# A change to a kernel

A Trainium2 kernel in Tile. Each change is traced through the code before it is run; then its result is given, and at the end why.

## The inputs

From the reference program:

~~~python
D_MODEL = 1024
BATCH = 1
SEQ = 128
DEPTH = 2
DEC_BATCH = 1
DEC_SEQ = 512
PAST_LEN = 128
GRID_W = 64
N_DIRS = 2
D_A = D_MODEL // 4
RW_HEAD = 64
H_A = D_A // RW_HEAD
LORA_W = 64
LORA_A = 64
LORA_G = 128
D_B = D_MODEL // 2
DIFF_DH = 64
H_B = D_B // (2 * DIFF_DH)
D_C = D_MODEL // 4
HY_ORDER = 2
HY_DIRS = 2
HY_BANDS = 16
HY_EMB = 1 + 2 * HY_BANDS
HY_FFN = 64
HY_TARGET = 1e-2
HY_SHORT_PCT = 0.3
HY_LONG_PCT = 1.5
D_FF = 4 * D_MODEL
ROPE_BASE = 10000.0
Q_BLOCK = 128
RMS_EPS = 1e-6
GN_EPS = 64e-5
COL_SIZES = (3 * D_A, 2 * LORA_W, 2 * LORA_A, LORA_G, D_B, D_B, D_B, 3 * D_C)
IN_COLS = sum(COL_SIZES)
kernel_name = 'hybrid_rwkv7_diffattn_hyena_dit_step'
_first_inputs = setup_inputs
_narrow_inputs = setup_inputs
~~~

The reference program's inputs, by name, type and shape:

~~~text
x_prompt: float32 [1, 128, 1024]
x_sample: float32 [1, 512, 1024]
state_rwkv: float32 [1, 2, 2, 4, 64, 64]
cache_k: float32 [1, 2, 128, 4, 2, 64]
cache_v: float32 [1, 2, 128, 4, 128]
c: float32 [1, 1024]
c_ctx: float32 [1024]
w_mod: float32 [2, 1024, 6144]
b_mod: float32 [2, 6144]
g_mix_pre: float32 [2, 1024]
g_mix_post: float32 [2, 1024]
g_ffn_pre: float32 [2, 1024]
g_ffn_post: float32 [2, 1024]
w_in: float32 [2, 1024, 3456]
rwkv_conv: float32 [2, 3, 768]
rwkv_w0: float32 [2, 2, 256]
rwkv_w2: float32 [2, 2, 64, 256]
rwkv_a0: float32 [2, 2, 256]
rwkv_a2: float32 [2, 2, 64, 256]
rwkv_g2: float32 [2, 128, 256]
rwkv_kk: float32 [2, 256]
rwkv_ka: float32 [2, 256]
rwkv_rk: float32 [2, 4, 64]
rwkv_ln_w: float32 [2, 256]
rwkv_ln_b: float32 [2, 256]
diff_lq1: float32 [2, 64]
diff_lk1: float32 [2, 64]
diff_lq2: float32 [2, 64]
diff_lk2: float32 [2, 64]
diff_subln: float32 [2, 128]
hy_conv_w: float32 [2, 3, 768]
hy_conv_b: float32 [2, 768]
hy_w1: float32 [2, 33, 64]
hy_b1: float32 [2, 64]
hy_freq: float32 [2, 64]
hy_w2: float32 [2, 64, 64]
hy_b2: float32 [2, 64]
hy_w3: float32 [2, 64, 1024]
hy_decay: float32 [2, 256]
hy_bias: float32 [2, 2, 256]
w_out: float32 [2, 1024, 1024]
w_ff1: float32 [2, 1024, 4096]
w_ff2: float32 [2, 4096, 1024]
~~~

## The kernel

This version passes the check below. Parts that the changes do not touch are left out, as marked.

~~~python
import math
from contextlib import ExitStack
import numpy as np
import concourse.bass as bass
import concourse.tile as tile
from concourse import mybir
F32 = mybir.dt.float32
F32R = mybir.dt.float32r
F16 = mybir.dt.float16
AF = mybir.ActivationFunctionType
ALU = mybir.AluOpType
AX = mybir.AxisListType
PSUM = bass.MemoryType.PSUM
P = 128
NL = 2
TL = 512
TC = 128
T = TL + TC
NT = T // P
D = 1024
KD = D // P
CW = math.exp(-0.5)
MAGIC = 1.5 * 2.0 ** 23
TWO_PI_HI = 6.28125
TWO_PI_LO = 2.0 * math.pi - 6.28125
V_GMP, V_GFP, V_RCONV, V_W0, V_A0, V_KK, V_KA, V_RK, V_LNW, V_LNB = 0, 8, 16, 34, 38, 42, 44, 46, 48, 50
V_HCONV, V_HCB, V_HBIAS, V_SUBLN, V_B1, V_FREQ, V_B2 = 52, 70, 76, 80, 81, 82, 83
NV = 84
def _round12(x):
    m, e = np.frexp(np.asarray(x, np.float64))
    return np.ldexp(np.rint(m * 4096.0) / 4096.0, e)
def _hl(c):
    h = _round12(c)
    return h.astype(np.float32), _round12(c - h).astype(np.float32)
def _consts():
# ... lines 36 to 41 left out
    tt, ss = s, t
# ... lines 43 to 64 left out
    cs = np.stack([np.tile(np.cos(ang), (2, 1)), np.tile(np.sin(ang) * sgn, (2, 1))], 1)
# ... lines 66 to 69 left out
        tl = np.linspace(0.0, 1.0, L, dtype=f32)[:, None]
# ... lines 71 to 87 left out
    def pack(ms):
        out = []
        for m in ms:
            h, l = _hl(m)
            for q in (h, l):
                out.append(q.reshape(-1, P, q.shape[1]).transpose(1, 0, 2).reshape(P, -1))
        return np.ascontiguousarray(np.stack(out, 1).reshape(P, -1))
# ... lines 95 to 99 left out
class Net:
    def __init__(self, ctx, tc, I, O, dbg=None, nl=NL):
        self.ctx, self.tc, self.nc, self.I, self.O = ctx, tc, tc.nc, I, O
        self.dbg = dbg or {}
        self.nl = nl
        self.n = 0
        self.rr = self.nff = 0
    def psum(self, c, **kw):
        for nm, n in kw.items():
            self.n += 1
            setattr(self, nm, c.enter_context(self.tc.tile_pool(name=f"{nm}_{self.n}", bufs=n, space=PSUM,
                                                                reuse_waits="tile")))
    def sb(self, c, name, bufs, side=None):
        self.n += 1
        kw = {} if side is None else {"side": side}
        return c.enter_context(self.tc.tile_pool(name=f"{name}_{self.n}", bufs=bufs, reuse_waits="tile", **kw))
    def t(self, pool, shape, dt=F32, tag=None, nm=None, bufs=None):
        self.n += 1
        nm = nm or tag
        kw = {} if bufs is None else {"bufs": bufs}
        return pool.tile(shape, dt, name=f"{nm}_{self.n}", tag=tag, **kw)
    def split(self, h, l, src, he="v", le="v"):
        self.copy(he, h, src)
        eng = {"v": self.nc.vector, "g": self.nc.gpsimd}[le]
        eng.tensor_tensor(out=l, in0=src, in1=h.bitcast(F32), op=ALU.subtract)
    def copy(self, e, out, in_):
        if e == "a":
            self.nc.scalar.copy(out, in_)
        elif e == "v":
            self.nc.vector.tensor_copy(out, in_)
        else:
            self.nc.gpsimd.tensor_copy(out, in_)
    def pairA(self, dt, nm):
        x = self.t(self.pA, [P, 2, T], dt, "A", nm)
        return x[:, 0], x[:, 1]
    def pb2(self, nm="b2"):
        return self.t(self.b2, [P, 2, 512], F32, "b2", nm)
    def phz(self, nm="hz"):
        return self.t(self.hz, [P, 2, 512], F32, "hz", nm)
    def pb1(self, nm="b1"):
        return self.t(self.b1, [P, 512], F32, "b1", nm)
    def pc1(self, nm="c1"):
        return self.t(self.c1, [P, 512], F32, "c1", nm)
    def tr(self, out, in_):
        self.nc.tensor.transpose(out, in_, self.ident)
    def mm3(self, out, a, b, first, last):
        nc = self.nc
        nc.tensor.matmul(out, a[0], b[0], start=first, stop=False)
        nc.tensor.matmul(out, a[0], b[1], start=False, stop=False)
        nc.tensor.matmul(out, a[1], b[0], start=False, stop=last)
    def hl_tiles(self, pool):
        if pool is None:
            return self.t(self.pwh, [P, 1024], F32R, "wh"), self.t(self.pwl, [P, 1024], F32R, "wl")
        return tuple(self.t(pool, [P, 1024], F32R, tg) for tg in ("sh", "sl"))
    def load_w(self, src, pool=None):
        nc = self.nc
        r = self.t(self.pwr, [P, 1024], F32, "wr")
        nc.sync.dma_start(r, src)
        h, l = self.hl_tiles(pool)
        self.rr += 1
        self.split(h, l, r, he="a" if self.rr % 2 else "v", le="g" if self.rr % 3 == 0 else "v")
        return h, l
    def col(self, i, n=1, p0=0, p1=P):
        return self.vec[p0:p1, i:i + n]
    def setup(self):
        nc, tc, ctx, I = self.nc, self.tc, self.ctx, self.I
        ep = lambda *a, **k: ctx.enter_context(tc.tile_pool(*a, **k))
        self.pc = ep(name="const", bufs=1)
        self.pl = ep(name="layer", bufs=2)
        self.pwr, self.pwh, self.pwl = ep(name="wr", bufs=3), ep(name="wh", bufs=2), ep(name="wl", bufs=2)
        self.pA = ep(name="A", bufs=8)
# ... lines 171 to 173 left out
        def cload(name, shape, dt=F32):
            x = self.t(pc, shape, dt, name)
            (nc.sync if dt == F32 else nc.gpsimd).dma_start(x, I["k_" + name])
            return x
# ... lines 178 to 201 left out
        nc, I = self.nc, self.I
        pl = self.pl
# ... lines 204 to 229 left out
        nc, I = self.nc, self.I
        ps = self.t(self.pm, [P, 512], F32, self.pmtag, "psmod")
# ... lines 232 to 258 left out
    def mt(self, pool, nm):
        return self.t(pool, [P, T], F32, "S", nm)[:, :512]
    def mod_cols(self, rows, js):
        ps = self.t(self.pm, [P, 512], F32, self.pmtag, "pscol")
        for a, j in enumerate(js):
            for q in range(4):
                o = (a * 4 + q) * 2
                self.nc.tensor.matmul(ps[:, o:o + 2], rows[:, q * P:(q + 1) * P], self.i2[:, j], start=True, stop=True)
        return ps[:, :16].rearrange("p (k c) -> p k c", c=2)
    def mod_scale(self, ps, gi, nm, vec):
        g = self.t(self.pl, [P, KD, 2], F32, nm)
        self.nc.vector.scalar_tensor_tensor(out=g, in0=ps, scalar=1.0,
                                            in1=vec[:, gi:gi + 8].unsqueeze(2).to_broadcast([P, KD, 2]),
                                            op0=ALU.add, op1=ALU.mult)
        return g
    def mod_shift(self, ps, nm):
        s = self.t(self.pl, [P, KD, 2], F32, nm)
        self.nc.vector.tensor_copy(s, ps)
        return s
    def mod_rows(self, rows, js):
        d = self.t(self.pd, [2, 1024], F32, f"grow{self.n}")
        for a, j in enumerate(js):
            self.nc.sync.dma_start(d[:, a * 512:a * 512 + 512], rows[32 * j:32 * j + 2])
        return d
    def mod_gate(self, d, pool):
        out = []
        for c in range(2):
            g = self.t(pool, [P, 1024], F32, f"gate{c}", bufs=1)
            self.nc.sync.dma_start(g, d[c:c + 1].partition_broadcast(P))
            out.append(g.rearrange("p (a b) -> p a b", a=2))
        return out
    def mods(self, l, pool):
        rs = []
        yield from self.mod_group(l, 0, pool, rs)
        self.S1 = self.mod_shift(self.mod_cols(rs[0], (0, 1)), "S1")
        self.G1 = self.mod_scale(self.mod_cols(rs[0], (2, 3)), V_GMP, "G1", self.vecs[l])
        yield
    def mods_late(self, l, pool, out):
        rs = []
        yield from self.mod_group(l, 1, pool, rs)
        d1 = self.mod_rows(rs[0], (0, 1))
        S2 = self.mod_shift(self.mod_cols(rs[0], (2, 3)), "S2")
        yield
        yield from self.mod_group(l, 2, pool, rs)
        G2 = self.mod_scale(self.mod_cols(rs[1], (0, 1)), V_GFP, "G2", self.vecs[l])
        d2 = self.mod_rows(rs[1], (2, 3))
        out += [d1, S2, G2, d2]
        yield
        if l + 1 < self.nl:
            yield from self.mods(l + 1, pool)
    def rstd(self, pool, ss, n, eps, shape, nm="rstd"):
        r = self.t(pool, shape, F32, nm + "m")
        self.nc.gpsimd.tensor_scalar(out=r, in0=ss, scalar1=1.0 / n, scalar2=eps, op0=ALU.mult, op1=ALU.add)
        o = self.t(pool, shape, F32, nm)
        self.nc.gpsimd.tensor_tensor(out=o, in0=r, in1=self.mhalf[:shape[0]].to_broadcast(shape), op=ALU.pow)
        return o
    def denseA(self, src, act, apart=False):
        h, l = self.load_w(src)
        ps = self.pb2("psA")
        def mm(k, i, a, b, hf):
            self.nc.tensor.matmul(ps[:, hf, :320], (h, l)[a][:, k * P:(k + 1) * P],
                                  act[b][k][:, hf * 320:hf * 320 + 320],
                                  start=k == 0 and i == 0, stop=k == KD - 1 and i == 2)
        parts = ((0, 0, 0), (1, 0, 1), (2, 1, 0))
        if apart:
            for hf in range(2):
                for k in range(KD):
                    for p in parts:
                        mm(k, *p, hf)
        else:
            for k in range(KD):
                for p in parts:
                    for hf in range(2):
                        mm(k, *p, hf)
        return ps[:, :, :320]
    def denseB(self, pss, srcs, act, order=None, need=None):
        n = len(srcs)
        order = order or range(n)
        for q, i in enumerate(order):
            for k in (2 * i, 2 * i + 1) if need else ():
                need(k)
            w = self.load_w(srcs[i])
            for j in range(NT):
                self.pairs(pss[j], w, act, i, j, q == 0, q == n - 1)
    def pairs(self, ps, w, act, i, j, first, last):
        for kk in range(2):
            k = 2 * i + kk
            a = (act[0][k][:, j * P:(j + 1) * P], act[1][k][:, j * P:(j + 1) * P])
            b = (w[0][:, kk * 512:kk * 512 + 512], w[1][:, kk * 512:kk * 512 + 512])
            self.mm3(ps, a, b, first and kk == 0, last and kk == 1)
    def five(self):
        return [self.pc1("psB") for _ in range(NT)]
    def dense_apart(self, ws, act):
        n = len(ws)
        for j in range(NT):
            ps = self.pc1("psD")
            for i in range(n):
                self.pairs(ps, ws[i], act, i, j, i == 0, i == n - 1)
            yield j, ps
    def ff_load(self, sa, px):
        w = {"raw": self.t(self.pwr, [P, 1024], F32, "wr", "ffa")}
        self.nc.sync.dma_start(w["raw"], sa)
        self.ff_split(w, w["raw"], ("B11", "B21"), px)
        return w
    def ff_split(self, w, x, nm, px):
        h, l = self.hl_tiles(None if self.nff % 2 else px)
        self.nff += 1
        self.split(h, l, x, "a", "v")
        for i, n in enumerate(nm):
            w[n] = (h[:, i * 512:i * 512 + 512], l[:, i * 512:i * 512 + 512])
    def ff_load_rest(self, w, sb, px):
        nc = self.nc
        a = w["raw"]
        b, t = (self.t(self.pwr, [P, 1024], F32, "wr", nm) for nm in ("ffb", "fft"))
        nc.sync.dma_start(b, sb)
        t4 = self.t(px, [P, 512], F32, "x4r", bufs=1)
        lo, hi = slice(0, 512), slice(512, 1024)
        sub = lambda o, x, y: nc.gpsimd.tensor_tensor(out=o, in0=x, in1=y, op=ALU.subtract)
        sub(t[:, hi], b[:, hi], b[:, lo])
        sub(b[:, lo], b[:, lo], a[:, lo])
        sub(t[:, lo], b[:, hi], b[:, lo])
        sub(t4, t[:, lo], a[:, hi])
        self.ff_split(w, b, ("T1", "B22"), px)
        self.ff_split(w, t, ("T2", "T3"), px)
        x = self.t(px, [P, 2, 512], F32R, "x4", bufs=1)
        self.split(x[:, 0], x[:, 1], t4, "a", "v")
        w["T4"] = (x[:, 0], x[:, 1])
    def ff_prod(self, w, a):
        ps = self.pc1("psF")[:, :320]
        for i in range(4):
            self.mm3(ps, [x[:, i * P:i * P + P] for x in w], a[i], i == 0, i == 3)
        return ps
    def ff_pair(self, w, A, tmp, out, early=False):
        nc = self.nc
        r = self.t(tmp, [P, 2, 2, 320], F32, "ym", "ffr")
        c11, c21, c12, c22 = r[:, 0, 0], r[:, 0, 1], r[:, 1, 0], r[:, 1, 1]
        add = lambda o, a, b, e=nc.vector, op=ALU.add: e.tensor_tensor(out=o, in0=a, in1=b, op=op)
        nc.scalar.copy(c12, self.ff_prod(w["B11"], A["A11"]))
        yield
        add(c11, c12, self.ff_prod(w["B21"], A["A12"]))
        yield
        if early:
            nc.scalar.activation(c21, self.ff_prod(w["T4"], A["A22"]), AF.Copy, scale=-1.0)
        nc.scalar.copy(c22, self.ff_prod(w["T1"], A["S1"]))
        add(c12, c12, self.ff_prod(w["T2"], A["S2"]))
        if early:
            add(c21, c21, c12, nc.gpsimd)
        p7 = self.ff_prod(w["T3"], A["S3"])
        add(c21, c21 if early else c12, p7)
        add(c12, c12, c22, nc.gpsimd)
        add(c22, c12, p7)
        add(c12, c12, self.ff_prod(w["B22"], A["S4"]))
        if not early:
            add(c21, c21, self.ff_prod(w["T4"], A["A22"]), op=ALU.subtract)
        for i, (h, l) in enumerate(out):
            x = r[:, i].rearrange("p a t -> p (a t)")
            nc.vector.scalar_tensor_tensor(out=x, in0=x, scalar=0.0, in1=x, op0=ALU.max, op1=ALU.mult)
            self.split(h, l, x, "a", "v")
        yield
    def ff_first(self, ys):
        A = {"A11": [], "A12": []}
        for y in ys:
            x = self.t(self.pA, [P, 2, 2, 320], F32R, "A", "ffA")
            self.split(x[:, 0], x[:, 1], y[:, :, :320], "a", "v")
            for b in range(2):
                A[("A11", "A12")[b]].append((x[:, 0, b], x[:, 1, b]))
        return A
    def ff_rest(self, ys, A, pool, tmp, parts):
        nc = self.nc
        v, g = nc.vector, nc.gpsimd
        tt = lambda e, o, a, b, op=ALU.subtract: e.tensor_tensor(out=o, in0=a, in1=b, op=op)
        for n in ("A22", "S1", "S2", "S3", "S4"):
            A[n] = []
        ts = {}
        for c0, c1, ks in parts:
            c = slice(c0, c1)
            for i in ks:
                y = ys[i]
                if i not in ts:
                    tl = lambda pl, tg: self.t(pl, [P, 2, 2, 320], F32R, tg, "ffS")
                    t1, t2 = (tl(*((pool, "Ax") if i < 2 else (self.pA, "A"))) for _ in range(2))
                    if i % 2 == 0:
                        t3 = tl(pool, "Ax")
                    ts[i] = (t1, t2, t3)
                    for n, x, q in (("A22", t2, 0), ("S1", t1, 0), ("S2", t1, 1), ("S3", t2, 1), ("S4", t3, i % 2)):
                        A[n].append((x[:, 0, q], x[:, 1, q]))
                t1, t2, t3 = ts[i]
                s = self.t(tmp, [P, 4, 320], F32, "f", "ffs")
                a11, a12 = y[:, 0, c0:c1], y[:, 1, c0:c1]
                a21, a22 = y[:, 0, 320 + c0:320 + c1], y[:, 1, 320 + c0:320 + c1]
                self.split(t2[:, 0, 0, c], t2[:, 1, 0, c], a22, "a", "v")
                tt(v, s[:, 0, c], a21, a22, ALU.add)
                tt(v, s[:, 1, c], s[:, 0, c], a11)
                tt(g, s[:, 2, c], a11, a21)
                tt(g, s[:, 3, c], a12, s[:, 1, c])
                self.split(t1[:, 0, :, c], t1[:, 1, :, c], s[:, :2, c], "a", "v")
                self.split(t2[:, 0, 1, c], t2[:, 1, 1, c], s[:, 2, c], "a", "v")
                self.split(t3[:, 0, i % 2, c], t3[:, 1, i % 2, c], s[:, 3, c], "a", "v")
            yield
    def conv(self, u, w0, step, out, bias=None):
        nc = self.nc
        wm, wc, wp = (self.col(w0 + j * step) for j in range(3))
        if bias is None:
            nc.scalar.activation(out, u, AF.Copy, scale=wc)
        else:
            nc.scalar.activation(out, u, AF.Identity, scale=wc, bias=bias)
        for a, b in ((0, TL), (TL, T)):
            nc.vector.scalar_tensor_tensor(out=out[:, a + 1:b], in0=u[:, a:b - 1], scalar=wm, in1=out[:, a + 1:b],
                                           op0=ALU.mult, op1=ALU.add)
            nc.vector.scalar_tensor_tensor(out=out[:, a:b - 1], in0=u[:, a + 1:b], scalar=wp, in1=out[:, a:b - 1],
                                           op0=ALU.mult, op1=ALU.add)
    def h2(self, x):
        return x.rearrange("p (h n) -> p h n", h=2)
    def mm640(self, lhsT, rhs, parts=P):
        ps = self.phz("ps640")
        pairs = lhsT if isinstance(lhsT, list) else [(lhsT, rhs)]
        for hf in range(2):
            for i, (a, b) in enumerate(pairs):
                self.nc.tensor.matmul(ps[:parts, hf, :320], a, b[:, hf * 320:hf * 320 + 320],
                                      start=i == 0, stop=i == len(pairs) - 1)
        return ps[:parts, :, :320]
    def headscale(self, pool, sq, n, eps, fn):
        nc = self.nc
        ps = self.pb1("pshs")
        for j in range(NT):
            nc.tensor.matmul(ps[:, 2 * j:2 * j + 2], sq[:, j * P:(j + 1) * P], self.hsum, start=True, stop=True)
        m = self.t(pool, [P, 2 * NT], F32, "hsm")
        nc.vector.tensor_scalar(out=m, in0=ps[:, :2 * NT], scalar1=1.0 / n, scalar2=eps, op0=ALU.mult, op1=ALU.add)
# ... lines 487 to 491 left out
        for a, b in ((0, 384), (384, T)):
            ps = self.pb1("pshb")
            for j in range(a, b, P):
                self.tr(ps[:, j - a:j - a + P], rb[:, j:j + P])
            fn(slice(a, b), ps[:, :b - a])
            yield
    def attention(self, l, pool, head, fill):
# ... lines 499 to 502 left out
        for n in range(len(todo) + 2):
            if n < len(todo):
                h, j = todo[n]
                if j == 0:
                    head = nxt
                    self.at_v(l, h, head)
                    head["yb"] = self.t(pool, [P, T], F32, "yb", bufs=1)
                if j == 2 and h < 3:
                    nxt = self.at_head(l, h + 1)
                units.append({"j": j, "h": h, "head": head})
            for k, f in enumerate(stages):
                if 0 <= n - k < len(todo):
                    f(units[n - k], pool)
            if n >= 16:
                next(fill, None)
        for _ in fill:
            pass
    def at_tile(self, nm):
        return self.t(self.pA, [P, 2, T], F32, "A", nm)
    def at_head(self, l, h):
        nc, I = self.nc, self.I
# ... lines 524 to 530 left out
        for m in range(2):
            r = slice(64 * m, 64 * m + 64)
            nc.sync.dma_start(qp[r, m, TL:], self.Qd[h][r, TL:])
        for isq in range(2):
# ... lines 535 to 539 left out
            if isq:
                for m in range(2):
                    r = slice(64 * m, 64 * m + 64)
                    nc.vector.tensor_tensor(out=qp[r, m, :TL], in0=u[r], in1=sh[r], op=ALU.add)
            else:
                nc.vector.tensor_tensor(out=kr[:, :TL], in0=u, in1=sh, op=ALU.add)
        return {"kr": kr, "qp": qp}
    def at_v(self, l, h, head):
        vt = self.at_tile("vt").rearrange("p a t -> p (a t)")[:, :(NT + 1) * P].rearrange("p (j t) -> p j t", t=P)
        hs = slice(h * P, (h + 1) * P)
        self.nc.sync.dma_start(vt[:, :NT], self.Vd[:, :, hs])
        self.nc.sync.dma_start(vt[:, NT], self.I["cache_v"][l][:, hs])
        head["vt"] = vt
    def at_scores(self, u, pool):
        nc, H, j = self.nc, u["head"], u["j"]
        lat = j < 4
        nk = u["nk"] = T if lat else TC
        pm = []
        s = self.t(pool, [P, 2], F32, "asum")
        for m in range(2):
            q = H["qp"][:, m, j * P:(j + 1) * P]
            ps = self.t(self.pss, [P, 1024], F32, "pss")
            if lat:
                nc.tensor.matmul(ps[:, :TL], q, H["kr"][:, :TL], start=True, stop=True)
                nc.tensor.matmul(ps[:, TL:T], q, H["kr"][:, TL:T], start=True, stop=True)
            else:
                nc.tensor.matmul(ps[:, :TC], q, H["kr"][:, T:T + TC], start=True, stop=True)
            mn = self.t(pool, [P, 1], F32, "amin")
            nc.vector.tensor_reduce(out=mn, in_=ps[:, :nk], axis=AX.X, op=ALU.min)
# ... lines 569 to 597 left out
        on = self.t(pool, [P, P], F32, "aon")
        ss = self.t(pool, [P, 1], F32, "ass")
        nc.scalar.activation(on, o, AF.Square, accum_out=ss)
# ... lines 601 to 610 left out
    def emit_mix(self, pool, mix, k):
        if k < 2:
            x = self.rw[k]["mix"]
            mix[0][k], mix[1][k] = x[:, 0], x[:, 1]
            return
        y = self.t(self.pwr, [P, 1024], F32, "wr", "ym")[:, :T]
        self.nc.sync.dma_start(y, self.Yd[k])
        x = self.t(pool, [P, 2, T], F32R, "M", bufs=6)
        self.split(x[:, 0], x[:, 1], y, "a", "g" if k % 3 == 2 else "v")
        mix[0][k], mix[1][k] = x[:, 0], x[:, 1]
        if "mix" in self.dbg:
            self.nc.sync.dma_start(self.dbg["mix"][k], y)
    @staticmethod
    def weave(*gens, back=None):
        gens = list(gens)
        while gens:
            for g in list(gens):
                try:
                    next(g)
                except StopIteration:
                    gens.remove(g)
            if back is not None:
                next(back, None)
    @staticmethod
    def mesh(*gens):
        gens = list(gens)
        while gens:
            for g in list(gens):
                try:
                    next(g)
                    yield
                except StopIteration:
                    gens.remove(g)
    @staticmethod
    def chain(*gens):
        for g in gens:
            yield from g
    def rw_operands(self, l, ur, pool, tmp):
        nc, I = self.nc, self.I
# ... lines 650 to 663 left out
        nc.scalar.activation(ug, ug0, AF.Tanh, scale=0.5)
        nc.vector.tensor_scalar(out=ug, in0=ug, scalar1=0.5, scalar2=0.5, op0=ALU.mult, op1=ALU.add)
        S = lambda nm: self.t(ptmp, [P, T], F32, "S", nm)
        self.rw = [{"ug": ug, "g2": g2} for _ in range(2)]
        def pair(nm):
            self.npair += 1
            if self.npair > 10:
                return self.t(self.pA, [P, 2, T], F32, "A", nm)
            return self.t(self.pA2, [P, 2, T], F32, "A2", nm)
        def start(p):
            w = self.rw[p]
            r, k, v = (ur[2 * i + p] for i in range(3))
            s = S("ksq")
            nc.scalar.activation(s, k, AF.Square, scale=self.col(V_KK + p))
            kk = S("kk")
            vt = self.t(pk, [P, T], F32, "vt")
            w.update(r=r, k=k, v=v, kk=kk, kds=self.t(pk, [P, T], F32, "bon"),
                     vt=vt.rearrange("p (j t) -> p j t", j=NT), s=[None] * 2, done=set())
            yield from self.headscale(psm, s, 0.25, 4e-12, lambda sl, bc: nc.vector.scalar_tensor_tensor(
                out=kk[:, sl], in0=k[:, sl], scalar=self.col(V_KK + p), in1=bc, op0=ALU.mult, op1=ALU.mult))
            yield from self.tokmajor(vt, v)
        def prep(p):
            return [self.rw_prep(l, p, d, self.rw[p], uw, ua, w2, a2, smask, S, pair, prw, psm) for d in range(2)]
        def tail(p):
            w = self.rw[p]
            toks = [pair("tok") for _ in range(2)]
            for d, tok in enumerate(toks):
                w["s"][d]["tok"] = tok.rearrange("p q (j t) -> p q j t", j=NT)
                for q in range(2):
                    yield from self.tokmajor(tok[:, q], w["s"][d]["BK"][:, q].rearrange("p j t -> p (j t)"))
            kds = w["bon"] = w["kds"]
            nc.vector.scalar_tensor_tensor(out=kds, in0=w["r"], scalar=self.col(V_RK + p), in1=kds,
                                           op0=ALU.mult, op1=ALU.mult)
            yield from self.each640([(self.bones, kds)], lambda sl, ps: nc.vector.tensor_tensor(
                out=kds[:, sl], in0=w["v"][:, sl], in1=ps, op=ALU.mult))
# ... lines 699 to 708 left out
        def groups(p):
            ss = self.rw[p]["s"]
            g = [{"ent": [(ss[d], j) for j in ss[d]["order"][a:a + 2]]} for a in (0, 2) for d in range(2)]
            return g + [{"ent": [(ss[0], 4), (ss[1], 4)]}]
# ... lines 713 to 720 left out
        def one_dir(p, Gs, d):
            for G, idx in ((Gs[d], (0, 1)), (Gs[2 + d], (0, 1)), (Gs[4], (d,))):
                while "tf" not in G:
                    yield
                yield from self.rw_states(l, p, G, idx, w_[p]["vt"], w_[p]["y5"], w_[p]["done"], pool)
            ready[p] += 1
        def finish_when(p):
            while ready[p] < 2:
                yield
            yield from finish(p)
        def inv_at(g, tick):
            for _ in range(tick):
                yield
            yield from g
# ... lines 735 to 760 left out
        for _ in back:
            pass
    def each640(self, pairs, fn):
        for hf in range(2):
            sl = slice(hf * 320, hf * 320 + 320)
            ps = self.pb1("ps640")[:, :320]
            for i, (a, b) in enumerate(pairs):
                self.nc.tensor.matmul(ps, a, b[:, sl], start=i == 0, stop=i == len(pairs) - 1)
            fn(sl, ps)
            yield
    def rw_prep(self, l, p, d, w, tw, ua, w2, a2, smask, S, pair, pool, psm):
        nc, I = self.nc, self.I
# ... lines 773 to 784 left out
        L = S("L")
# ... lines 786 to 799 left out
        ZR = pair("ZR")
        Z, R = ZR[:, 0], ZR[:, 1]
        nc.scalar.activation(R, Lc, AF.Exp, scale=-CW)
        pend = self.t(pool, [P, NT], F32, "pend", bufs=4)
        nc.vector.tensor_copy(pend, v5(R)[:, :, end])
        nc.scalar.activation(Z, sw, AF.Exp, scale=-CW)
        pi = L
        nc.scalar.activation(pi, Lc, AF.Exp, scale=CW)
# ... lines 808 to 810 left out
        BK = pair("BK")
# ... lines 812 to 834 left out
    def tokmajor(self, out, src):
        for a, b in ((0, 384), (384, T)):
            ps = self.pb1("pstr")
            for j in range(a, b, P):
                self.tr(ps[:, j - a:j - a + P], src[:, j:j + P])
            self.nc.scalar.copy(out[:, a:b], ps[:, :b - a])
            yield
    def bank4(self, pool, tag):
        return self.t(pool, [P, 512], F32, tag).rearrange("p (u t) -> p u t", u=4)
    def rw_inverse(self, G, pG, pool, ci):
# ... lines 845 to 871 left out
        H = lambda nm, bufs, dt=F16: self.t(pG, [P, 4, P], dt, nm, bufs=bufs)
# ... lines 873 to 881 left out
        ps = self.bank4(self.px, "px")
# ... lines 883 to 906 left out
        ps = self.bank4(self.px, "px")
# ... lines 908 to 911 left out
        ps = self.bank4(self.px, "px")
# ... lines 913 to 917 left out
    def rw_states(self, l, p, G, idx, vt, yacc, done, pool):
        nc, O = self.nc, self.O
        gb, gk, tf = G["gb"], G["gk"], G["tf"]
        for i in idx:
# ... lines 922 to 932 left out
            X = self.t(pool, [P, P], F32, "sX")
# ... lines 934 to 938 left out
            SA = self.t(pool, [P, P], F32, "sA")
# ... lines 940 to 976 left out
    def sinp(self, pool, out, x, shape):
        nc = self.nc
        q = self.t(pool, shape, F32, "hs", "hq")
        nc.vector.tensor_scalar(out=q, in0=x, scalar1=1.0 / (2.0 * math.pi), scalar2=MAGIC, op0=ALU.mult, op1=ALU.add)
        nc.vector.tensor_scalar(out=q, in0=q, scalar1=-MAGIC, scalar2=None, op0=ALU.add)
        nc.vector.scalar_tensor_tensor(out=x, in0=q, scalar=-TWO_PI_HI, in1=x, op0=ALU.mult, op1=ALU.add)
        nc.vector.scalar_tensor_tensor(out=x, in0=q, scalar=-TWO_PI_LO, in1=x, op0=ALU.mult, op1=ALU.add)
        nc.vector.tensor_scalar(out=x, in0=x, scalar1=3.14159250, scalar2=-3.14159250, op0=ALU.min, op1=ALU.max)
        nc.scalar.activation(out, x, AF.Sin)
    def filter_nets(self, tp):
        nc, I = self.nc, self.I
# ... lines 988 to 1024 left out
    def filter_spectra(self, l, f, tp):
# ... lines 1026 to 1028 left out
        for o in range(2):
# ... lines 1030 to 1056 left out
            for cs, op in enumerate((ALU.add, ALU.subtract)):
# ... lines 1058 to 1065 left out
                F = self.t(tp, [P, 2, 512], F32, "hF", bufs=1)
# ... lines 1067 to 1089 left out
    def cload(self, pool, shape, src, tag, bufs):
        x = self.t(pool, shape, F32R, tag, bufs=bufs)
        self.nc.gpsimd.dma_start(x, src)
        return x
    def hyena_consts(self, pool):
        f = [self.cload(pool, [P, 1024], self.I["k_dftf"][:, i * 1024:(i + 1) * 1024], f"dftf{i}", 1) for i in range(4)]
        f = [x.rearrange("p (q k c) -> p q k c", q=2, k=2) for x in f]
        self.dftf = {(par, cs): f[2 * par + cs] for par in range(2) for cs in range(2)}
        c = self.cload(pool, [P, 1024], self.I["k_dftc"], "dftc", 1)
        self.dftc = c.rearrange("p (s q c) -> p s q c", s=4, q=2)
    def dft_piece(self, pool, src, par, cs):
        i = par * 2 + cs
        x = self.cload(pool, [P, 1024], self.I[src][:, i * 1024:(i + 1) * 1024], "dft", 4)
        return x.rearrange("p (q k c) -> p q k c", q=2, k=2)
    def long_conv(self, l, o, z, gate, pool, last=False):
        nc = self.nc
        nrm = self.nrm[l]
        H = lambda dt, nm: self.t(pool, [P, 512], dt, "H", nm, bufs=13)
        c2 = lambda x: x.rearrange("p (a c) -> p a c", c=256)
        F = []
# ... lines 1110 to 1129 left out
        Z = []
# ... lines 1131 to 1147 left out
        ps = self.pb1("psz")
# ... lines 1149 to 1152 left out
        def cmul(zr, zi, fr, fi, w):
            t1, t2, t3 = (c2(H(F32, "cm"))[:, :w] for _ in range(3))
            nc.vector.tensor_tensor(out=t1, in0=zr, in1=fr, op=ALU.mult)
            nc.gpsimd.tensor_tensor(out=t2, in0=zi, in1=fi, op=ALU.mult)
            nc.vector.tensor_tensor(out=t1, in0=t1, in1=t2, op=ALU.subtract)
            nc.vector.tensor_tensor(out=t3, in0=zr, in1=fi, op=ALU.mult)
            nc.gpsimd.tensor_tensor(out=zi, in0=zi, in1=fr, op=ALU.mult)
            nc.vector.tensor_tensor(out=t3, in0=t3, in1=zi, op=ALU.add)
            return t1, t3
        fm = [F[cs][:, :1024].rearrange("p (m f c) -> p m f c", m=2, f=2) for cs in range(2)]
        ym = [cmul(c2(Z[0][m]), c2(Z[1][m]), fm[0][:, m], fm[1][:, m], 2) for m in range(2)]
# ... lines 1164 to 1205 left out
    def hyena(self, l, x, pool):
        c = self.cload(pool, [P, 1024], self.I["k_dftc"], "dftc", 1)
        self.dftc = c.rearrange("p (s q c) -> p s q c", s=4, q=2)
        z1 = self.long_conv(l, 0, x[4:6], x[0:2], pool)
        z2 = self.long_conv(l, 1, z1, x[2:4], pool, True)
        for ct in range(2):
            self.nc.sync.dma_start(self.Yd[6 + ct], z2[ct])
# ... lines 1213 to 1226 left out
    def norm_tok(self, x, out, pool, junk=None):
        nc = self.nc
        ss = self.t(pool, [P, 1], F32, "ss")
        nc.scalar.activation(out if junk is None else junk, x, AF.Square, accum_out=ss)
        r = self.rstd(pool, ss, D, 1e-6, [P, 1])
        nc.vector.tensor_scalar(out=out, in0=x, scalar1=r, scalar2=None, op0=ALU.mult)
    def act_tiles(self):
        x = [self.t(self.pA, [P, 2, T], F32R, "A", f"act{k}") for k in range(KD)]
        return [y[:, 0] for y in x], [y[:, 1] for y in x]
    def norm_raw(self, xn, j0, j1, G, S, ys):
        nc = self.nc
        a, b = j0 * P, j1 * P
        for i in range(4):
            for q in range(2):
                k = i + 4 * q
                y = ys[i][:, q]
                ps = self.pb1("pstr")
                for j in range(j0, j1):
                    self.tr(ps[:, j * P - a:j * P - a + P], xn[j][:, k * P:(k + 1) * P])
                c = int(j0 == 4)
                if c and q:
                    nc.vector.tensor_scalar(out=y[:, a:b], in0=ps[:, :b - a], scalar1=G[:, k, c:c + 1],
                                            scalar2=S[:, k, c:c + 1], op0=ALU.mult, op1=ALU.add)
                else:
                    nc.scalar.activation(y[:, a:b], ps[:, :b - a], AF.Identity, scale=G[:, k, c:c + 1],
                                         bias=S[:, k, c:c + 1])
    def norm_feat(self, xn, j0, j1, G, S, act, pool, two=False):
        nc = self.nc
        a, b = j0 * P, j1 * P
# ... lines 1256 to 1267 left out
    def prologue(self, xsrc, setup):
# ... lines 1269 to 1271 left out
            ph = self.sb(c, "hf", 2, "right")
# ... lines 1273 to 1294 left out
        return act
    def column(self, l, i, act, out, apart=False, scale=1.0):
        ps = self.denseA(self.I["w_in"][l, i], act, apart)
        self.nc.scalar.activation(self.h2(out), ps, AF.Copy, scale=scale)
        if "u" in self.dbg:
            self.nc.sync.dma_start(self.dbg["u"][i], out)
    def hyena_rwkv_columns(self, l, act, pR, ph, stack):
        hx = []
        for i in range(6):
# ... lines 1304 to 1306 left out
            self.conv(u, V_HCONV + i, 6, x, bias=self.col(V_HCB + i))
            hx.append(x)
        self.hyena(l, hx, self.sb(stack, "hy", 1))
        ur = [None] * 9
        for i in (6, 7, 8, 0, 2, 4, 1, 3, 5):
# ... lines 1312 to 1320 left out
    def qkv_columns(self, l, act, pv):
        nc, I, O = self.nc, self.I, self.O
        for h in range(4):
            for i in (4 + h, h):
                u = self.t(self.pS, [P, T], F32, "S")
                self.column(l, i, act, u, scale=-0.125 if i < 4 else 1.0)
                nc.sync.dma_start(self.Qd[i], u)
                if i >= 4:
# ... lines 1329 to 1342 left out
    def layer(self, l, act, xsrc, xdst):
        nc, tc, I, O = self.nc, self.tc, self.I, self.O
        self.vec = self.vecs[l]
        last = l == self.nl - 1
        self.nlam, self.slw, self.omka, self.hb, self.hka = self.sm[l]
        dram = lambda nm, shape: self.t(self.pd, shape, F32, f"{nm}{l}")
        self.Yd = [dram(f"mix{i}_", [P, T]) for i in range(KD)]
        self.Qd = [dram(f"qk{i}_", [P, T]) for i in range(8)]
# ... lines 1351 to 1353 left out
        cR, c = ExitStack(), ExitStack()
        self.pS = self.sb(c, "q", 4, "right")
        pR = self.sb(cR, "ur", 9, "right")
        with ExitStack() as c1:
            self.psum(c1, b2=2, hz=1)
            with ExitStack() as ch:
                ur = self.hyena_rwkv_columns(l, act, pR, self.sb(ch, "hx", 1), ch)
            self.pA2 = self.sb(c, "ra", 10)
            prw = self.sb(c, "rw", 2)
            pk = self.sb(c, "rk", 2)
            ptmp, psm = self.sb(cR, "rt", 7, "right"), self.sb(cR, "rv", 2, "right")
            for _ in self.rw_operands(l, ur, (pk, prw), (ptmp, psm)):
                pass
            head0 = self.qkv_columns(l, act, ptmp)
        cR.close()
        prs, prg = self.sb(c, "rs", 2, "right"), self.sb(c, "rg", 2, "right")
        with ExitStack() as ca:
            self.psum(ca, pss=2, pst=1, pso=1)
            self.attention(l, self.sb(ca, "at", 2), head0, self.rw_begin(prs, prg))
        with c:
            self.psum(c, px=3, pq=2, pm=1)
            self.pmtag = "pm"
            self.rw_scan(l, prs, prg, self.sb(c, "rf", 1), self.mods_late(l, self.pS, late))
        d1, S2, G2, d2 = late
        with ExitStack() as c0:
            self.psum(c0, c1=6)
            pacc = self.sb(c0, "acc", 1, "right")
            acc = [self.t(pacc, [P, D], F32, f"acc{j}") for j in range(NT)]
            pm = self.sb(c0, "nm", 2, "right")
            pwx = self.sb(c0, "wx", 2, "right")
            with ExitStack() as c:
                pM = self.sb(c, "M", 1)
                pw = self.sb(c, "w4", 2)
                px = self.sb(c, "x", 3)
                gate = self.mod_gate(d1, px)
                mix = [[None] * KD, [None] * KD]
                pss = self.five()
                self.denseB(pss, [I["w_out"][l, 0, i] for i in range(4)], mix, (1, 2, 3, 0),
                            lambda k: self.emit_mix(pM, mix, k))
                for j in range(NT):
                    self.copy("a", acc[j][:, :512], pss[j])
                ws = [self.load_w(I["w_out"][l, 1, i], pw if i < 2 else None) for i in range(4)]
                for j, ps in self.dense_apart(ws, mix):
                    x = self.t(px, [P, D], F32, "x")
                    nc.sync.dma_start(x, xsrc[j])
                    self.postnorm([acc[j][:, :512], ps], x, gate[j == 4], pm)
                    nc.sync.dma_start(x1d[j], x)
                    if "x1" in self.dbg:
                        nc.sync.dma_start(self.dbg["x1"][j], x)
                    self.norm_tok(x, acc[j], pm)
                    if j == 2:
                        ys = [self.t(self.pA, [P, 2, T], F32, "A", "yr") if i < 2 else
                              self.t(pm, [P, 2, T], F32, "ym", "yr") for i in range(4)]
                        self.norm_raw(acc, 0, 3, G2, S2, ys)
                        A = self.ff_first(ys)
            cx = ExitStack()
            pax = self.sb(cx, "Ax", 6, "right")
            pf = self.sb(c0, "f", 8)
            wsrc = lambda p: (I["w_ff1"][l, 2 * p], I["w_ff1"][l, 2 * p + 1])
            fresh = lambda: [self.t(pf, [P, 2, T], F32R, "f") for _ in range(2)]
            parts = lambda fs: [(x[:, 0], x[:, 1]) for x in fs]
            for ch in range(4):
                f = []
                if ch == 0:
                    f = [fresh(), fresh()]
                    w = [self.ff_load(wsrc(0)[0], pwx)]
                    self.ff_load_rest(w[0], wsrc(0)[1], pwx)
                    w.append(self.ff_load(wsrc(1)[0], pwx))
                    g = [self.ff_pair(w[p], A, pm, parts(f[p]), True) for p in range(2)]
                    for _ in range(2):
                        for x in g:
                            next(x)
                    rest = self.ff_rest(ys, A, pax, pf, ((0, 192, (0, 1, 2)), (192, 320, (0, 1, 2)), (0, 320, (3,))))
                    self.norm_raw(acc, 3, 4, G2, S2, ys)
                    next(rest)
                    self.norm_raw(acc, 4, 5, G2, S2, ys)
                    for _ in rest:
                        pass
                    self.ff_load_rest(w[1], wsrc(1)[1], pwx)
                    for x in g:
                        for _ in x:
                            pass
                for p in range(len(f), 4):
                    f.append(fresh())
                    q = 4 * ch + p
                    w = self.ff_load(wsrc(q)[0], pwx)
                    self.ff_load_rest(w, wsrc(q)[1], pwx)
                    for _ in self.ff_pair(w, A, pm, parts(f[p])):
                        pass
                fs = [x for y in f for x in y]
                fh, fl = [x[:, 0] for x in fs], [x[:, 1] for x in fs]
                if ch == 3:
                    cx.close()
                    px = self.sb(c0, "x", 2, "right")
                    gate = self.mod_gate(d2, px)
                for hf in range(2):
                    src = [I["w_ff2"][l, ch, hf, i] for i in range(4)]
                    hs = slice(hf * 512, hf * 512 + 512)
                    if ch < 3 or hf == 0:
                        pss = self.five()
                        self.denseB(pss, src, (fh, fl))
                        for j in range(NT):
                            if ch == 0:
                                self.copy("a", acc[j][:, hs], pss[j])
                            else:
                                nc.vector.tensor_tensor(out=acc[j][:, hs], in0=pss[j], in1=acc[j][:, hs], op=ALU.add)
            if not last:
                act = self.act_tiles()
            ws = [self.load_w(x, pwx if i < 2 else px) for i, x in enumerate(src)]
            for j, ps in self.dense_apart(ws, (fh, fl)):
                x = self.t(px, [P, D], F32, "x")
                nc.sync.dma_start(x, x1d[j])
                a = acc[j][:, 512:]
                nc.vector.tensor_tensor(out=a, in0=ps, in1=a, op=ALU.add)
                self.postnorm([acc[j][:, :512], a], x, gate[j == 4], pm)
                nc.sync.dma_start(xdst[j], x)
                if not last:
                    self.norm_tok(x, acc[j], pm)
                    if j == 2:
                        self.norm_feat(acc, 0, 3, self.G1, self.S1, act, pm)
            if not last:
                self.norm_feat(acc, 3, 5, self.G1, self.S1, act, pm)
        return act
    def run(self):
        setup = self.setup()
        next(setup)
        x0 = self.I["x"]
        xs = [x0] + [self.t(self.pd, [NT, P, D], F32, f"x2_{l}") for l in range(self.nl - 1)] + [self.O["y"]]
        self.Fd = [self.t(self.pd, [2, 2, P, 1280], F32, f"spec{l}") for l in range(self.nl)]
        act = self.prologue(x0, setup)
        for l in range(self.nl):
            act = self.layer(l, act, xs[l], xs[l + 1])
_COLS_A = list(range(1152, 2176)) + list(range(0, 1152)) + list(range(2688, 3456))
def _arrays(inp):
    A = np.ascontiguousarray
# ... lines 1489 to 1504 left out
    def cols(x):
        return x.reshape(NL, -1, P).transpose(0, 2, 1)
    def pad(x):
        return np.concatenate([x, np.zeros_like(x)], 1)[:, :, None]
# ... lines 1509 to 1528 left out
_OUTS = {"y": (NT, P, D), "stT": (NL, 2, 2, P, 64), "ck": (NL, 4, P, P), "cv": (NL, P, 512)}
def _results(o):
    y = o["y"].reshape(T, D)
    st = o["stT"].reshape(NL, 2, 4, 64, 64).transpose(0, 1, 2, 4, 3)[None]
    ck = o["ck"].reshape(NL, 4, 2, 64, P).transpose(0, 4, 1, 2, 3)[None]
    cv = o["cv"].reshape(NL, P, 4, P)[None]
    A = np.ascontiguousarray
    return A(y[None, TL:]), A(y[None, :TL]), A(st), A(ck), A(cv)
def kernel(**inputs):
    import concourse.bacc as bacc
    from concourse.bass_utils import run_bass_kernel_spmd
    arrays = _arrays(inputs)
    nc = bacc.Bacc("TRN2", target_bir_lowering=False, num_devices=1)
    I = {k: nc.dram_tensor(f"in_{k}_dram", v.shape, mybir.dt.from_np(v.dtype), kind="ExternalInput").ap()
         for k, v in arrays.items()}
    O = {k: nc.dram_tensor(f"out_{k}_dram", s, F32, kind="ExternalOutput").ap() for k, s in _OUTS.items()}
    with tile.TileContext(nc, schedule_with_timeline_sim=True) as tc, ExitStack() as ctx:
        Net(ctx, tc, I, O).run()
    r = run_bass_kernel_spmd(nc, [{f"in_{k}_dram": v for k, v in arrays.items()}], core_ids=[0])
    return _results({k: r.results[0][f"out_{k}_dram"] for k in _OUTS})
~~~

## The check

Each version is built for the chip and then run in the instruction-level simulator with its race detector on. The run must end, and the outputs must be finite and agree with the reference within bounds. A version can fail by a data race, a semaphore race, a deadlock, NaN or inf, wrong values, a read of memory that it has not written, or a refusal by the build. The simulator fills memory that was never written with NaN and refuses most reads of bytes that still belong to an earlier tile. Tile gives a tile its slot at its first write; tiles of one tag take their slots in the order in which the code first writes them, while other ready work may be reordered; a deadlock over slots is found when the kernel is built. The race detector takes semaphore waits and drains, with what follows from them, as order. Queue order serves between TensorE's matmuls and transposes, except in the row-tile case below; on another engine it does not order a compute instruction's write after an earlier compute instruction's read, whatever the distance. It also counts as data races, when nothing orders them, two engines on one PSUM bank and 32-partition quadrant, reads included; two matmuls from different row tiles of one tiling mode into one bank and quadrant; and two Pool instructions in which different Q7 cores both read or both write the same 16 partitions, the cores being counted from each operand's start partition. A wait on an engine's compute instruction covers its earlier compute instructions. Most reads of SBUF or PSUM bytes last written under another tensor's name are refused, padding included.

## Change 1, to the kernel above

~~~diff
--- before.py
+++ after.py
@@ -388,33 +388,43 @@
         for i in range(4):
             self.mm3(ps, [x[:, i * P:i * P + P] for x in w], a[i], i == 0, i == 3)
         return ps
-    def ff_pair(self, w, A, tmp, out, early=False):
+    def ff_plain(self, sa, sb, px, A, tmp, out):
+        nc = self.nc
+        w = [self.load_w(x, px) for x in (sa, sb)]
+        w = [[(h[:, q:q + 512], l[:, q:q + 512]) for q in (0, 512)] for h, l in w]
+        yield
+        r = self.t(tmp, [P, 2, 2, 320], F32, "ym", "ffr")
+        for hf in range(2):
+            for c in range(2):
+                ps = self.pc1("psF")[:, :320]
+                for q in range(2):
+                    for i in range(4):
+                        self.mm3(ps, [x[:, i * P:i * P + P] for x in w[c][q]], A[("A11", "A12", "A21", "A22")[2 * hf + q]][i],
+                                 q == 0 and i == 0, q == 1 and i == 3)
+                nc.scalar.activation(r[:, c, hf], ps, AF.Relu)
+            yield
+        self.ff_square(r, out)
+        yield
+    def ff_square(self, r, out):
+        for i, (h, l) in enumerate(out):
+            x = r[:, i].rearrange("p a t -> p (a t)")
+            self.nc.vector.scalar_tensor_tensor(out=x, in0=x, scalar=0.0, in1=x, op0=ALU.max, op1=ALU.mult)
+            self.split(h, l, x, "a", "v")
+    def ff_pair(self, w, A, tmp, out):
         nc = self.nc
         r = self.t(tmp, [P, 2, 2, 320], F32, "ym", "ffr")
         c11, c21, c12, c22 = r[:, 0, 0], r[:, 0, 1], r[:, 1, 0], r[:, 1, 1]
         add = lambda o, a, b, e=nc.vector, op=ALU.add: e.tensor_tensor(out=o, in0=a, in1=b, op=op)
         nc.scalar.copy(c12, self.ff_prod(w["B11"], A["A11"]))
-        yield
         add(c11, c12, self.ff_prod(w["B21"], A["A12"]))
-        yield
-        if early:
-            nc.scalar.activation(c21, self.ff_prod(w["T4"], A["A22"]), AF.Copy, scale=-1.0)
         nc.scalar.copy(c22, self.ff_prod(w["T1"], A["S1"]))
         add(c12, c12, self.ff_prod(w["T2"], A["S2"]))
-        if early:
-            add(c21, c21, c12, nc.gpsimd)
-        p7 = self.ff_prod(w["T3"], A["S3"])
-        add(c21, c21 if early else c12, p7)
+        add(c21, c12, self.ff_prod(w["T3"], A["S3"]))
         add(c12, c12, c22, nc.gpsimd)
-        add(c22, c12, p7)
+        add(c22, c21, c22, nc.gpsimd)
         add(c12, c12, self.ff_prod(w["B22"], A["S4"]))
-        if not early:
-            add(c21, c21, self.ff_prod(w["T4"], A["A22"]), op=ALU.subtract)
-        for i, (h, l) in enumerate(out):
-            x = r[:, i].rearrange("p a t -> p (a t)")
-            nc.vector.scalar_tensor_tensor(out=x, in0=x, scalar=0.0, in1=x, op0=ALU.max, op1=ALU.mult)
-            self.split(h, l, x, "a", "v")
-        yield
+        add(c21, c21, self.ff_prod(w["T4"], A["A22"]), op=ALU.subtract)
+        self.ff_square(r, out)
     def ff_first(self, ys):
         A = {"A11": [], "A12": []}
         for y in ys:
@@ -423,38 +433,40 @@
             for b in range(2):
                 A[("A11", "A12")[b]].append((x[:, 0, b], x[:, 1, b]))
         return A
-    def ff_rest(self, ys, A, pool, tmp, parts):
+    def ff_rest(self, ys, A, pool, tmp):
         nc = self.nc
         v, g = nc.vector, nc.gpsimd
         tt = lambda e, o, a, b, op=ALU.subtract: e.tensor_tensor(out=o, in0=a, in1=b, op=op)
-        for n in ("A22", "S1", "S2", "S3", "S4"):
+        tl = lambda pl, tg: self.t(pl, [P, 2, 2, 320], F32R, tg, "ffS")
+        for n in ("A21", "A22", "S1", "S2", "S3", "S4"):
             A[n] = []
-        ts = {}
-        for c0, c1, ks in parts:
-            c = slice(c0, c1)
-            for i in ks:
-                y = ys[i]
-                if i not in ts:
-                    tl = lambda pl, tg: self.t(pl, [P, 2, 2, 320], F32R, tg, "ffS")
-                    t1, t2 = (tl(*((pool, "Ax") if i < 2 else (self.pA, "A"))) for _ in range(2))
-                    if i % 2 == 0:
-                        t3 = tl(pool, "Ax")
-                    ts[i] = (t1, t2, t3)
-                    for n, x, q in (("A22", t2, 0), ("S1", t1, 0), ("S2", t1, 1), ("S3", t2, 1), ("S4", t3, i % 2)):
-                        A[n].append((x[:, 0, q], x[:, 1, q]))
-                t1, t2, t3 = ts[i]
-                s = self.t(tmp, [P, 4, 320], F32, "f", "ffs")
-                a11, a12 = y[:, 0, c0:c1], y[:, 1, c0:c1]
-                a21, a22 = y[:, 0, 320 + c0:320 + c1], y[:, 1, 320 + c0:320 + c1]
-                self.split(t2[:, 0, 0, c], t2[:, 1, 0, c], a22, "a", "v")
-                tt(v, s[:, 0, c], a21, a22, ALU.add)
-                tt(v, s[:, 1, c], s[:, 0, c], a11)
-                tt(g, s[:, 2, c], a11, a21)
-                tt(g, s[:, 3, c], a12, s[:, 1, c])
-                self.split(t1[:, 0, :, c], t1[:, 1, :, c], s[:, :2, c], "a", "v")
-                self.split(t2[:, 0, 1, c], t2[:, 1, 1, c], s[:, 2, c], "a", "v")
-                self.split(t3[:, 0, i % 2, c], t3[:, 1, i % 2, c], s[:, 3, c], "a", "v")
-            yield
+        t2s = []
+        for i, y in enumerate(ys):
+            if i % 2 == 0:
+                t0 = tl(tmp, "f")
+            x, t2 = t0[:, :, i % 2], tl(pool, "Ax")
+            t2s.append(t2)
+            self.split(x[:, 0], x[:, 1], y[:, 0, 320:], "a", "v")
+            self.split(t2[:, 0, 0], t2[:, 1, 0], y[:, 1, 320:], "a", "v")
+            A["A21"].append((x[:, 0], x[:, 1]))
+            A["A22"].append((t2[:, 0, 0], t2[:, 1, 0]))
+        yield
+        for i, y in enumerate(ys):
+            t1, t2 = tl(self.pA, "A"), t2s[i]
+            if i % 2 == 0:
+                t3 = tl(pool, "Ax")
+            s = self.t(tmp, [P, 4, 320], F32, "f", "ffs")
+            a11, a21, a12, a22 = y[:, 0, :320], y[:, 0, 320:], y[:, 1, :320], y[:, 1, 320:]
+            tt(v, s[:, 0], a21, a22, ALU.add)
+            tt(v, s[:, 1], s[:, 0], a11)
+            tt(g, s[:, 2], a11, a21)
+            tt(g, s[:, 3], a12, s[:, 1])
+            self.split(t1[:, 0], t1[:, 1], s[:, :2], "a", "v")
+            self.split(t2[:, 0, 1], t2[:, 1, 1], s[:, 2], "a", "v")
+            self.split(t3[:, 0, i % 2], t3[:, 1, i % 2], s[:, 3], "a", "v")
+            for n, x, q in (("S1", t1, 0), ("S2", t1, 1), ("S3", t2, 1), ("S4", t3, i % 2)):
+                A[n].append((x[:, 0, q], x[:, 1, q]))
+        yield
     def conv(self, u, w0, step, out, bias=None):
         nc = self.nc
         wm, wc, wp = (self.col(w0 + j * step) for j in range(3))
@@ -1416,30 +1428,24 @@
                 f = []
                 if ch == 0:
                     f = [fresh(), fresh()]
-                    w = [self.ff_load(wsrc(0)[0], pwx)]
-                    self.ff_load_rest(w[0], wsrc(0)[1], pwx)
-                    w.append(self.ff_load(wsrc(1)[0], pwx))
-                    g = [self.ff_pair(w[p], A, pm, parts(f[p]), True) for p in range(2)]
+                    g = [self.ff_plain(*wsrc(p), (pwx, None)[p], A, pm, parts(f[p])) for p in range(2)]
                     for _ in range(2):
                         for x in g:
                             next(x)
-                    rest = self.ff_rest(ys, A, pax, pf, ((0, 192, (0, 1, 2)), (192, 320, (0, 1, 2)), (0, 320, (3,))))
+                    rest = self.ff_rest(ys, A, pax, pf)
                     self.norm_raw(acc, 3, 4, G2, S2, ys)
+                    self.norm_raw(acc, 4, 5, G2, S2, ys)
                     next(rest)
-                    self.norm_raw(acc, 4, 5, G2, S2, ys)
-                    for _ in rest:
-                        pass
-                    self.ff_load_rest(w[1], wsrc(1)[1], pwx)
                     for x in g:
                         for _ in x:
                             pass
+                    next(rest)
                 for p in range(len(f), 4):
                     f.append(fresh())
                     q = 4 * ch + p
                     w = self.ff_load(wsrc(q)[0], pwx)
                     self.ff_load_rest(w, wsrc(q)[1], pwx)
-                    for _ in self.ff_pair(w, A, pm, parts(f[p])):
-                        pass
+                    self.ff_pair(w, A, pm, parts(f[p]))
                 fs = [x for y in f for x in y]
                 fh, fl = [x[:, 0] for x in fs], [x[:, 1] for x in fs]
                 if ch == 3:
~~~

### Trace

1. The hunks, in the diff's order.
- `ff_plain` (new): two `load_w` calls (tags "wr", "sh"/"sl" or "wh"/"wl"), `r` of tag "ym" in `pm`, four "c1" PSUM tiles, Relu on ScalarE.
- `ff_square` (new): the old tail of `ff_pair`, moved out.
- `ff_pair`: no longer a generator, `early` is gone, `p7` is read once, `c22` is formed on GpSimd.
- `ff_rest`: new `A21` in tiles `t0` of tag "f"; `t2` moves to "Ax", `t1` to "A"; two phases.
- `layer`, ch 0: `ff_plain` replaces `ff_load`/`ff_load_rest`/`ff_pair`; the second phase of `rest` runs after both generators end.
- `layer`, p loop: plain call of `ff_pair`.

2. Arithmetic of `ff_pair`. Write P1=B11·A11, P2=B21·A12, P5=T1·S1, P6=T2·S2, P7=T3·S3, P3=B22·S4, P4=T4·A22. The old code gave c21=P1+P6+P7−P4, c12=P1+P6+P5+P3, c22=P1+P6+P5+P7. New: `add(c21, c12, ...T3...)` gives P1+P6+P7; `add(c12, c12, c22, nc.gpsimd)` gives P1+P6+P5; `add(c22, c21, c22, nc.gpsimd)` gives P1+P6+P7+P5, and P4 is subtracted from c21 only afterwards. The sums match. Both GpSimd adds have SBUF operands starting at partition 0, so each Q7 core keeps its own 16 partitions. Every VectorE add has one PSUM input.

3. Arithmetic of `ff_plain`. In `ff_load`, `sa` splits into B11 (low) and B21 (high); `sb` holds B12 and B22. `w[c][q]` follows this. c=0, hf=0 gives B11·A11+B21·A12 into `r[:, 0, 0]`, equal to c11. c=0, hf=1 gives B11·A21+B21·A22 into `r[:, 0, 1]`, the c21 block. c=1, hf=0 gives B12·A11+B22·A12 into `r[:, 1, 0]`, the c12 block. `start` is set only at `q == 0 and i == 0`, on a fresh bank of 320 columns. Relu followed by `max(x,0)*x` equals relu squared. ScalarE may read PSUM and write fp32 SBUF. At hf=1 the keys "A21" and "A22" exist, because `next(rest)` comes before the drain loop.

4. Reads of `ys`. Phase 1 reads `y[:, 0, 320:]` and `y[:, 1, 320:]`. `norm_raw(acc, 0, 3)` wrote columns 0..384, `(3, 4)` 384..512, `(4, 5)` 512..640; all three are traced before `next(rest)`. `t0[:, :, i % 2]` has shape [P, 2, 320], so `x[:, 0]`, `x[:, 1]` are the high and low halves. Every byte read has its writer.

5. Weight slots. `pwx` has 2 bufs; pair 0 takes two "sh" and two "sl". Pair 1 passes `None` and takes two "wh" and two "wl" from pools of 2 bufs; the earlier holders are `ws[2]`, `ws[3]`, released after `dense_apart`. All four pairs of tiles are released after the hf=1 matmuls, before `ff_load` at p=2 needs one. `self.nff` parity only chooses between two pools of equal depth. These tags fit exactly.

6. Tags "Ax" and "f". "Ax" has 6 bufs: four `t2` plus two `t3` make 6. "f" has 8 bufs: four `fresh()` tiles, two `t0`, two left for the rotating `s`. `t0` is released after the hf=1 matmuls of both pairs; p=2 and p=3 then bring the total of `fresh()` tiles to 8. Each tile is 1280 fp32 elements per partition, so no tag grows.

7. Tag "ym" lives in `pm = self.sb(c0, "nm", 2, "right")`, 2 slots. The line `self.t(pm, [P, 2, T], F32, "ym", "yr")` makes `ys[2]` and `ys[3]` of that tag, both written by `norm_raw(acc, 0, 3, ...)`. Both slots are full. `r = self.t(tmp, [P, 2, 2, 320], F32, "ym", "ffr")` in `ff_plain` gets `tmp = pm`. Its first write is the Relu into `r[:, 0, 0]`, at the second `next(x)`. That write needs `ys[2]` or `ys[3]` released. Whether `postnorm` (left out) also uses "ym" is not printed; further use could only add demand.

8. The passing code also writes `r` early with both slots full, a count that needs resolving. There the early matmuls were P1 and P2 for two pairs, 4 "c1" tiles, leaving 2 of 6; `norm_raw` uses `b1`. All of `rest`, the last readers of `ys`, depended neither on `r` nor on those tiles: `s` had 8 free "f" slots since `fresh()` tiles were still unwritten, and `t1`, `t2` for i≥2 reused "A" slots. So `ys[2]`, `ys[3]` could be released first, and `r` then received slots through reordering.

9. In the new code the last readers of `ys[2]`, `ys[3]` are in phase 2: `tt(v, s[:, 0], a21, a22, ALU.add)` and the three after it. They write `s = self.t(tmp, [P, 4, 320], F32, "f", "ffs")`. Does `s` depend on `r`? The code's write order in tag "f" is: `t0` (i=0), `t0` (i=2), then `f[0][0]`, `f[0][1]` by `ff_square` of pair 0, then `f[1][0]`, `f[1][1]` by pair 1, then `s` for i=0..3, since `next(rest)` now follows the drain loop. Tiles of one tag are first written in code order, so `s` for i=0 cannot be written before `f[1][1]`.

10. The cycle, followed. `f[0][0]` is first written by `self.split(h, l, x, "a", "v")`, where `x = r[:, i]`, so it needs `r`. `r` needs a "ym" slot. A slot frees when `ys[2]` is released, after `s` for i=2 is written. That `s` comes after `f[0][0]` in tag order. So `r` → `ys[2]` release → `s` → `f[0][0]` → `r`. The same chain holds through `ys[3]`. No reordering of ready work breaks it, and free "f" slots do not help, as the order of first writes is fixed.

11. Tag "A", 8 bufs: `ys[0]`, `ys[1]`, four "ffA" tiles make 6; `t1` needs four. i=0 and 1 take the two free slots, i=2 and 3 take those of `ys[0]`, `ys[1]` once their `s` reads end. Total 8; this tag alone closes. The earlier "mix" tiles of `rw_scan` are in left-out lines.

12. Removed blocks. `ff_load_rest` for pairs 0 and 1 goes, and with it the first uses of "x4r" and "x4", which p=2 still allocates and writes before reading. No explicit semaphore is removed; Tile derives waits from accesses, including the write of `c12` on VectorE after the GpSimd add. Pool sizes are unchanged, so no space sum is formed.

13. Weighing. Values, operands, PSUM flags and the tags "sh", "wh", "Ax", "A" close. The one fault is the slot cycle of steps 9 and 10 between "ym" (2 slots) and the write order of "f". It holds on every schedule and arises in layer 0, chunk 0. A deadlock over slots is found when the kernel is built, ahead of any simulated fault. The forecast is a deadlock.

Verdict before the run: it deadlocks (chance of passing: 6 in 100).

### Result

The version deadlocked.

~~~text
DeadlockException: Deadlock detected!
Tile ffr_1947_7873 (needed by I-7899, InstActivation from kernel.py::404) is waiting for a slot of tag 'ym' of pool 'nm_1800' (bufs=2); all of that tag's slots are held by yr_1889_7678, yr_1890_7679.
Tile wh_1997_8231 (needed by I-8233, InstTensorCopy from kernel.py::127) is waiting for a slot of tag 'wh' of pool 'wh' (bufs=2); all of that tag's slots are held by wh_1942_7863, wh_1945_7869.
Tile psF_1977_8107 (needed by I-8108, InstMatmult from kernel.py::147) is waiting for a slot of tag 'c1' of pool 'c1_1793' (bufs=6); all of that tag's slots are held by psF_1948_7874, psF_1949_7900, psF_1951_7927, psF_1952_7953, psF_1975_8049, psF_1976_8075.
Tile fft_2016_8358 (needed by I-8361, InstTensorTensor from kernel.py::376) is waiting for a slot of tag 'wr' of pool 'wr' (bufs=3); all of that tag's slots are held by ffa_2012_8351, ffb_1994_8223, ffb_2015_8357.
If the tiles on a line above must be live at the same time, raise bufs= for their tag or give some of them another tag.
  line 1551, in kernel: with tile.TileContext(nc, schedule_with_timeline_sim=True) as tc, ExitStack() as ctx:
~~~

## Trying a fix

Steps 9 and 10 found it: `ffr_1947` waits for tag 'ym' (bufs=2), held by `yr_1889` and `yr_1890`, whose phase 2 readers follow `ff_square` in tag "f". The 'wh', 'c1' and 'wr' lines queue behind. Phase 2 must precede `ff_square`; `ff_plain` already yields there.

~~~diff
--- before.py
+++ after.py
@@ -1438,7 +1438,9 @@
                     next(rest)
                     for x in g:
+                        next(x)
+                    next(rest)
+                    for x in g:
                         for _ in x:
                             pass
-                    next(rest)
                 for p in range(len(f), 4):
                     f.append(fresh())
~~~

Tag "f" is now written as two `t0`, four `s`, then the `fresh()` tiles, so phase 2 needs no `r` and frees both "ym" slots. The eight "psF" tiles exceed the six "c1" slots, but phase 2 uses no PSUM and the first four drain once `r` has a slot. Tag "A" likely closes at 8 and "Ax" at 6; no pool grows. The remaining risk is a second fault, such as values or a race, that the deadlock hid. Chance of passing: 88 in 100.

The patched version passed the check.

The run confirms that tracing phase 2 of `rest` after the hf=1 products and ahead of `ff_square` cures the deadlock, and that no race or wrong value stood behind it; the patched version was not run on a chip. What is given up is the squares' place in code order ahead of phase 2. Taking `r` out of tag "ym" is another place to mend. The forecast on tag "A" guessed at left-out lines, as its "likely" says.

## Why change 1 failed

The deciding rule is Tile's, stated in the check: tiles of one tag are first written in code order, even where a slot is free and other work is ready. The kernel before the change also wrote `r` early in "ym", but all of `rest` came before any write to a `fresh()` tile, so the last reads of `ys` never stood behind a tile computed from `r`.

On a chip. The build stops while the instructions are being ordered, so no program exists and nothing reaches a chip.

The trace in hindsight. No step needs correction for the outcome. Steps 7, 9 and 10 decided it: the message confirms the two holders and an activation as the blocked first write. The link from `s` to the `fresh()` tiles is not printed in the message; it rests on the tag-order rule, and the passing run of the patched version bears it out. The patch moves phase 2 ahead of the squares; it also puts the hf=1 products of pair 1 ahead of the squares of pair 0, which frees no "ym" slot. The doubt about `postnorm` in step 7 is settled for this wait, as the message lists no holder but "yr" tiles. Step 8 relies on a `b1` pool whose creation is not printed, and step 11 on left-out "mix" tiles. The releases counted in step 5 depend on the hf=1 matmuls, and the cycle blocks those of pair 1; the trace did not foresee the "c1", "wh" and "wr" waits.

To carry over. When a change moves the last readers of tiles that fill a tag, list for each tile waiting on that tag what those readers write, and check whether code order in the written tag puts them behind a tile that is itself computed from the waiting one. Free slots in that written tag do not break such a cycle.
